# A change to a kernel

A Trainium2 kernel in Tile. Each change is traced through the code before it is run; then its result is given, and at the end why.

## The inputs

From the reference program:

~~~python
D_MODEL = 2048
BATCH = 1
SEQ = 256
DEPTH = 1
CHUNK = 64
Q_BLOCK = 128
EPS = 1e-6
MIX_WIDTH = D_MODEL
N_GROUPS = 4
GROUP_WIDTH = MIX_WIDTH // N_GROUPS
CONV_WIDTH = 3
POOL_WINDOWS = (2, 4, 8, 16)
POOL_GROUP_DIM = GROUP_WIDTH // len(POOL_WINDOWS)
GLA_HEADS = 4
GLA_VALUE_DIM = GROUP_WIDTH // GLA_HEADS
GLA_KEY_DIM = GLA_VALUE_DIM // 2
GLA_RANK = 16
GLA_TAU = 16.0
FOX_HEADS = 4
FOX_HEAD_DIM = GROUP_WIDTH // FOX_HEADS
FOX_GATE_BIAS = 3.0
D_FF = -(-8 * D_MODEL // (3 * 256)) * 256
IN_SPLITS = (
    GROUP_WIDTH, GROUP_WIDTH, GROUP_WIDTH,
    GROUP_WIDTH,
    GLA_HEADS * GLA_KEY_DIM, GLA_HEADS * GLA_KEY_DIM, GROUP_WIDTH, GROUP_WIDTH, GLA_RANK,
    GROUP_WIDTH, GROUP_WIDTH, GROUP_WIDTH, FOX_HEADS,
)
IN_COLS = sum(IN_SPLITS)
kernel_name = 'hybrid_conv_pool_gla_fox_trunk'
_first_inputs = setup_inputs
_narrow_inputs = setup_inputs
~~~

The reference program's inputs, by name, type and shape:

~~~text
x: float32 [1, 256, 2048]
norm_mix_g: float32 [1, 2048]
w_in: float32 [1, 2048, 5140]
conv_w: float32 [1, 3, 1, 512]
pool_w: float32 [1, 4, 128, 128]
pool_scale: float32 [1, 512]
gla_w_decay: float32 [1, 16, 256]
gla_b_decay: float32 [1, 256]
gla_out_g: float32 [1, 128]
fox_q_g: float32 [1, 128]
fox_k_g: float32 [1, 128]
fox_b_f: float32 [1, 4]
w_out: float32 [1, 2048, 2048]
norm_ffn_g: float32 [1, 2048]
w_gate: float32 [1, 2048, 5632]
w_up: float32 [1, 2048, 5632]
w_down: float32 [1, 5632, 2048]
~~~

## The kernel

This version passes the check below.

~~~python
from contextlib import ExitStack
import numpy as np
import concourse.bass as bass
import concourse.tile as tile
from concourse import mybir
from concourse._compat import with_exitstack
F32 = mybir.dt.float32
BF16 = mybir.dt.bfloat16
F32R = mybir.dt.float32r
U8 = mybir.dt.uint8
AF = mybir.ActivationFunctionType
ALU = mybir.AluOpType
AX = mybir.AxisListType
P = 128
T = 256
D = 2048
KT = D // P
FF = 5632
FT = FF // P
EPS = 1e-6
LOOK = 3
AHEAD = 200
WARM = 10
LEVELS = (32, 16, 8, 4, 2, 1)
CB, CC, CH, PU = 0, 512, 1024, 1536
GQ, GK, GV, GG, GA = 2048, 2304, 2560, 3072, 3584
FQ, FK, FV, FGATE = 3600, 4112, 4624, 5136
P_G1, P_G2, P_CONV, P_PSC, P_BDEC, P_OUTG, P_FQG, P_FKG, P_BF = 0, 16, 32, 44, 48, 50, 51, 52, 53
NPAR = 54
C_ID, C_ONE, C_CAUS, C_RST, C_CNT, NCON = 0, 128, 384, 640, 896, 960
def shape_constants():
    c = np.zeros((P, NCON), np.float32)
    i = np.arange(P)
    s, t = i[:, None], i[None, :]
    c[:, C_ID:C_ID + P] = s == t
    c[:, C_ONE:C_ONE + T] = 1.0
    c[:, C_CAUS + P:C_CAUS + T] = np.where(t <= s, 0.0, -1e30)
    c[:, C_RST:C_RST + T] = (np.arange(T) % 64) != 0
    for g in range(4):
        n = 2 << g
        c[:, C_CNT + 16 * g:C_CNT + 16 * (g + 1)] = np.float32(1.0) / np.minimum(np.arange(16) + 1, n).astype(np.float32)
    m = [(s // (2 * h) == t // (2 * h)) & (s // h != t // h) for h in LEVELS]
    m.append((s < 64) & (t >= 64))
    return c, np.stack(m, axis=1).astype(np.float32)
@with_exitstack
def trunk_kernel(ctx: ExitStack, tc: tile.TileContext, a, out):
    nc = tc.nc
    V, S, PE = nc.vector, nc.scalar, nc.tensor
    keep = ctx.enter_context(tc.tile_pool(name="keep", bufs=1))
    wpool = ctx.enter_context(tc.tile_pool(name="wpool", bufs=4))
    ev = ctx.enter_context(tc.tile_pool(name="ev", bufs=2))
    psA = ctx.enter_context(tc.tile_pool(name="psA", bufs=6, space=bass.MemoryType.PSUM))
    psM = ctx.enter_context(tc.tile_pool(name="psM", bufs=2, space=bass.MemoryType.PSUM))
    def acc():
        return psA.tile([P, 512], F32, name="acc")
    def misc():
        return psM.tile([P, 512], F32, name="misc")
    xT = keep.tile([P, KT, T], F32, name="xT")
    par = keep.tile([P, NPAR], F32, name="par")
    con = keep.tile([P, NCON], F32, name="con")
    u = keep.tile([P, KT, 2, T], F32R, name="u")
    rb = keep.tile([P, T], F32, name="rb")
    rcol = keep.tile([P, 2], F32, name="rcol")
    mixer = ExitStack()
    mx = mixer.enter_context(tc.tile_pool(name="mx", bufs=1))
    k4 = mixer.enter_context(tc.tile_pool(name="k4", bufs=7))
    k2 = mixer.enter_context(tc.tile_pool(name="k2", bufs=2))
    msk = mx.tile([P, 7, P], U8, name="msk")
    wdec = mx.tile([16, T], F32, name="wdec")
    poolw = mx.tile([P, 4, P], F32, name="poolw")
    y = mx.tile([P, KT, 2, T], F32R, name="y")
    wsm = y[:, 0:4].rearrange("p a b t -> p (a b t)").rearrange("p (k c) -> p k c", k=KT)
    wsm_raw = k2.tile([P, KT, 20], F32, name="wsm_raw", tag="ar", bufs=2)
    ident = con[:, C_ID:C_ID + P]
    ones = con[:, C_ONE:C_ONE + P]
    staged = {}
    issued = [0]
    total = a["wall"].shape[0]
    def stage_through(n, ahead=AHEAD, parts=1):
        while issued[0] <= min(n, total - 1):
            i = issued[0]
            raw = wpool.tile([P, 1024], F32, name="raw", bufs=3)
            hi = wpool.tile([P, 1024], F32R, name="hi")
            lo = wpool.tile([P, 1024], F32R, name="lo")
            with tc.high_priority(offset=ahead):
                for q in range(parts):
                    c = slice(q * 1024 // parts, (q + 1) * 1024 // parts)
                    nc.sync.dma_start(out=raw[:, c], in_=a["wall"][i][:, c])
                    S.copy(out=hi[:, c], in_=raw[:, c])
                    V.tensor_tensor(out=lo[:, c], in0=raw[:, c], in1=hi[:, c].bitcast(F32), op=ALU.subtract)
            staged[i] = (hi, lo)
            issued[0] += 1
    tasks = []
    used = [0]
    def side(n):
        while n > 0 and tasks:
            try:
                next(tasks[0])
                n -= 1
            except StopIteration:
                tasks.pop(0)
    def next_chunk():
        i = used[0]
        used[0] += 1
        stage_through(i + LOOK)
        return staged.pop(i)
    def block_fm(rhs, order, steps=0, tail=False):
        b = [acc(), acc()]
        n = len(order)
        for c0 in range(0, n, 4):
            hi, lo = next_chunk()
            hi = hi.rearrange("p (k c) -> p k c", k=4)
            lo = lo.rearrange("p (k c) -> p k c", k=4)
            for kk in range(4):
                k = order[c0 + kk]
                first, last = c0 + kk == 0, c0 + kk == n - 1
                if tail:
                    continue
                for m in range(2):
                    cs = slice(m * P, (m + 1) * P)
                    def whole():
                        PE.matmul(b[m], lhsT=hi[:, kk, cs], rhs=rhs[:, k], start=first, stop=last)
                    def rest():
                        PE.matmul(b[m][:, T:], lhsT=lo[:, kk, cs], rhs=rhs[:, k, 0], start=False, stop=False,
                                  skip_group_check=True)
                    for f in (whole, rest) if first else (rest, whole):
                        f()
            if tail:
                turns = [(kk, m) for kk in range(4) for m in range(2)]
                if c0 + 4 == n:
                    turns = [(kk, m) for m in range(2) for kk in range(4)]
                for kk, m in turns:
                    k = order[c0 + kk]
                    cs = slice(m * P, (m + 1) * P)
                    o = b[m][:, :T]
                    PE.matmul(o, lhsT=hi[:, kk, cs], rhs=rhs[:, k, 0], start=c0 + kk == 0, stop=False)
                    PE.matmul(o, lhsT=hi[:, kk, cs], rhs=rhs[:, k, 1], start=False, stop=False)
                    PE.matmul(o, lhsT=lo[:, kk, cs], rhs=rhs[:, k, 0], start=False, stop=c0 + kk == n - 1)
            side(steps)
        return b
    def block_lead():
        b = [acc(), acc()]
        for k0 in range(0, KT, 2):
            if k0 % 4 == 0:
                hi, lo = [v.rearrange("p (k c) -> p k c", k=4) for v in next_chunk()]
            def whole():
                for k in (k0, k0 + 1):
                    for m in range(2):
                        PE.matmul(b[m], lhsT=hi[:, k % 4, m * P:(m + 1) * P], rhs=u[:, k], start=k == 0,
                                  stop=k == KT - 1)
            def rest():
                for k in (k0, k0 + 1):
                    for m in range(2):
                        PE.matmul(b[m][:, T:], lhsT=lo[:, k % 4, m * P:(m + 1) * P], rhs=u[:, k, 0], start=False,
                                  stop=False, skip_group_check=True)
            end = k0 + 2 == KT
            for f in (rest, whole) if end else (whole, rest):
                f()
        return b
    def block_tm(steps=0):
        b = [acc(), acc()]
        for c0 in range(0, KT, 2):
            hi, lo = next_chunk()
            hi = hi.rearrange("p (k c) -> p k c", k=2)
            lo = lo.rearrange("p (k c) -> p k c", k=2)
            for kk in range(2):
                k = c0 + kk
                for t in range(2):
                    ts = slice(t * P, (t + 1) * P)
                    PE.matmul(b[t], lhsT=u[:, k, 0, ts], rhs=hi[:, kk], start=k == 0, stop=False)
                    PE.matmul(b[t], lhsT=u[:, k, 1, ts], rhs=hi[:, kk], start=False, stop=False)
                    PE.matmul(b[t], lhsT=u[:, k, 0, ts], rhs=lo[:, kk], start=False, stop=k == KT - 1)
            side(steps)
        return b
    def halves(bank):
        t1 = ev.tile([P, T], F32, name="t1")
        S.copy(out=t1, in_=bank[:, T:])
        t2 = ev.tile([P, T], F32, name="t2")
        V.tensor_tensor(out=t2, in0=bank[:, :T], in1=t1, op=ALU.add)
        return t2
    def split_into(dst, src):
        S.copy(out=dst[:, 0], in_=src)
        V.tensor_tensor(out=dst[:, 1], in0=src, in1=dst[:, 0].bitcast(F32), op=ALU.subtract)
    def split_scaled(dst, src, scale):
        S.activation(out=dst[:, 0], in_=src, func=AF.Copy, scale=scale)
        V.scalar_tensor_tensor(out=dst[:, 1], in0=src, scalar=scale, in1=dst[:, 0].bitcast(F32),
                               op0=ALU.mult, op1=ALU.subtract)
    def rsqrt_of(dst, src, pool, mul, n):
        v = pool.tile([P, n], F32, name=f"rs_v{n}")
        V.tensor_scalar(out=v, in0=src, scalar1=mul, scalar2=EPS, op0=ALU.mult, op1=ALU.add)
        r = pool.tile([P, n], F32, name=f"rs_r{n}")
        S.activation(out=r, in_=v, func=AF.Sqrt)
        V.reciprocal(out=r, in_=r)
        q = pool.tile([P, n], F32, name=f"rs_q{n}")
        V.tensor_tensor(out=q, in0=r, in1=r, op=ALU.mult)
        V.tensor_tensor(out=q, in0=q, in1=v, op=ALU.mult)
        V.tensor_scalar(out=q, in0=q, scalar1=-0.5, scalar2=1.5, op0=ALU.mult, op1=ALU.add)
        V.tensor_tensor(out=dst, in0=r, in1=q, op=ALU.mult)
    def token_rstd(sq):
        ps = misc()
        for t in range(2):
            PE.matmul(ps[:, t:t + 1], lhsT=sq[:, t * P:(t + 1) * P], rhs=con[:, C_ONE:C_ONE + 1], start=True, stop=True)
        rsqrt_of(rcol, ps[:, 0:2], ev, 1.0 / D, 2)
        yield
        yield
        ps2 = misc()
        for t in range(2):
            dg = ev.tile([P, P], F32, name="dg")
            V.tensor_scalar(out=dg, in0=ident, scalar1=rcol[:, t:t + 1], scalar2=None, op0=ALU.mult)
            PE.matmul(ps2[:, t * P:(t + 1) * P], lhsT=ones, rhs=dg, start=True, stop=True)
        S.copy(out=rb, in_=ps2[:, :T])
        yield
    first = tc.high_priority(offset=1000)
    first.__enter__()
    idle = k2.tile([P, 512], BF16, name="idle", tag="ee", bufs=1)
    V.memset(idle, 0.0)
    S.copy(out=rcol, in_=idle[:, 0:2])
    warm = misc()
    for i in range(WARM):
        PE.matmul(warm, lhsT=idle[:, 0:P], rhs=idle, start=True, stop=True)
    def split_u(k):
        g = par[:, P_G1 + k:P_G1 + k + 1]
        S.activation(out=u[:, k, 0], in_=xT[:, k], func=AF.Copy, scale=g)
        V.scalar_tensor_tensor(out=u[:, k, 1], in0=xT[:, k], scalar=g, in1=u[:, k, 0].bitcast(F32),
                               op0=ALU.mult, op1=ALU.subtract)
    nc.scalar.dma_start(out=par, in_=a["par"])
    V.memset(wsm.bitcast(F32), 0.0)
    for j in range(4):
        for h in (0, 2):
            ks = slice(4 * j + h, 4 * j + h + 2)
            nc.sync.dma_start(out=xT[:, ks], in_=a["xT"][:, ks])
            if h == 0:
                stage_through(j, 0, 2)
            split_u(4 * j + h)
            split_u(4 * j + h + 1)
    nc.sync.dma_start(out=wsm_raw, in_=a["wsm"])
    first.__exit__(None, None, None)
    nc.sync.dma_start(out=con, in_=a["con"])
    nc.sync.dma_start(out=wdec, in_=a["wdec"])
    msk_raw = k4.tile([P, 7, P], F32, name="msk_raw", tag="k4")
    nc.sync.dma_start(out=msk_raw, in_=a["msk"])
    nc.sync.dma_start(out=poolw, in_=a["poolw"])
    sq = mx.tile([P, T], F32, name="sq")
    bs = acc()
    def first_norm():
        for j in range(4):
            part = k4.tile([P, 4, T], F32, name="sqp", tag="k4")
            S.activation(out=part, in_=xT[:, 4 * j:4 * j + 4], func=AF.Square)
            if j == 0:
                total_sq = part
            else:
                V.tensor_tensor(out=total_sq, in0=total_sq, in1=part, op=ALU.add)
            yield
        half = total_sq[:, 0:2]
        V.tensor_tensor(out=half, in0=half, in1=total_sq[:, 2:4], op=ALU.add)
        V.tensor_tensor(out=sq, in0=half[:, 0], in1=half[:, 1], op=ALU.add)
    def split_small():
        for c, w, s0 in ((0, 16, 0), (32, 4, 16)):
            S.copy(out=wsm[:, :, c:c + w], in_=wsm_raw[:, :, s0:s0 + w])
            V.tensor_tensor(out=wsm[:, :, 64 + c:64 + c + w], in0=wsm_raw[:, :, s0:s0 + w],
                            in1=wsm[:, :, c:c + w].bitcast(F32), op=ALU.subtract)
    def log_sigmoid(m, e, part, shape):
        S.activation(out=e, in_=e, func=AF.Exp, scale=-1.0)
        yield
        z = k2.tile(shape, F32, name="lsz", tag="qe", bufs=2)[part]
        V.tensor_scalar(out=z, in0=e, scalar1=2.0, scalar2=None, op0=ALU.add)
        w = k2.tile(shape, F32, name="lsw", tag="ke", bufs=2)[part]
        V.reciprocal(out=w, in_=z)
        yield
        yield
        yield
        yield
        V.tensor_tensor(out=z, in0=e, in1=w, op=ALU.mult)
        V.tensor_tensor(out=w, in0=z, in1=z, op=ALU.mult)
        yield
        V.tensor_scalar(out=e, in0=w, scalar1=1.0 / 13, scalar2=None, op0=ALU.mult)
        for c in (11, 9, 7, 5, 3):
            V.scalar_tensor_tensor(out=e, in0=e, scalar=1.0 / c, in1=w, op0=ALU.add, op1=ALU.mult)
            yield
        V.scalar_tensor_tensor(out=e, in0=e, scalar=1.0, in1=z, op0=ALU.add, op1=ALU.mult)
        V.scalar_tensor_tensor(out=m, in0=e, scalar=-2.0, in1=m, op0=ALU.mult, op1=ALU.add)
        yield
    gqT = k2.tile([P, 2, T], F32, name="gqT", bufs=1)
    gkT = k2.tile([P, 2, T], F32, name="gkT", bufs=1)
    cum = k2.tile([P, 2, T], F32, name="cum", bufs=1)
    pt = [k2.tile([P, 4, P], F32, name=f"pt{i}", bufs=1) for i in range(3)]
    fcum = mx.tile([36, T], F32, name="fcum")
    fmin = mx.tile([36, T], F32, name="fmin")
    fe = mx.tile([36, T], F32, name="fe")
    fhl = [mx.tile([36, T], F32R, name=f"fhl{i}") for i in range(2)]
    sel = mx.tile([36, 512], F32R, name="sel")
    fcol = mx.tile([P, 2, 4], F32, name="fcol")
    fsel = slice(32, 36)
    def gates():
        t1 = k2.tile([36, 512], F32, name="sm1", tag="qe", bufs=2)
        S.copy(out=t1, in_=bs[64:100])
        t2 = k2.tile([36, 512], F32, name="sm2", tag="ke", bufs=2)
        V.tensor_tensor(out=t2, in0=bs[0:36], in1=t1, op=ALU.add)
        z = k2.tile([36, T], F32, name="smz", tag="qe", bufs=2)
        V.tensor_tensor(out=z, in0=t2[:, :T], in1=t2[:, T:], op=ALU.add)
        V.tensor_tensor(out=z, in0=z, in1=rb[0:36], op=ALU.mult)
        yield
        fs = slice(32, 36)
        bf = par[fs, P_BF:P_BF + 1]
        V.tensor_scalar(out=fmin[fs], in0=z[fs], scalar1=bf, scalar2=0.0, op0=ALU.add, op1=ALU.min)
        S.activation(out=fe[fs], in_=z[fs], func=AF.Abs, bias=bf)
        ps = misc()
        for f in range(2):
            PE.matmul(ps[:, f * T:(f + 1) * T], lhsT=wdec[:, f * P:(f + 1) * P], rhs=z[0:16], start=True, stop=True)
        m = k2.tile([P, 2, T], F32, name="gm", tag="ar", bufs=2)
        e = k2.tile([P, 2, T], F32, name="ge", tag="ee", bufs=1)
        for f in range(2):
            bd = par[:, P_BDEC + f:P_BDEC + f + 1]
            pf = ps[:, f * T:(f + 1) * T]
            V.tensor_scalar(out=m[:, f], in0=pf, scalar1=bd, scalar2=0.0, op0=ALU.add, op1=ALU.min)
            S.activation(out=e[:, f], in_=pf, func=AF.Abs, bias=bd)
        yield
        yield from log_sigmoid(m, e, slice(0, P), [P, 2, T])
        for f in range(2):
            V.tensor_tensor_scan(out=cum[:, f], data0=con[:, C_RST:C_RST + T], data1=m[:, f], initial=0.0,
                                 op0=ALU.mult, op1=ALU.add)
        yield
    def forget():
        fs = slice(32, 36)
        yield from log_sigmoid(fmin[fs], fe[fs], fs, [36, T])
        V.tensor_tensor_scan(out=fcum[fs], data0=con[fs, C_ONE:C_ONE + T], data1=fmin[fs], initial=0.0,
                             op0=ALU.mult, op1=ALU.add)
        V.tensor_scalar(out=sel[fs].rearrange("p (h q) -> p h q", h=4),
                        in0=ident[fs, 32:36, None].broadcast_to([4, 4, P]), scalar1=-1.0, scalar2=None, op0=ALU.mult)
        V.tensor_copy(out=fhl[0][fs], in_=fcum[fs])
        V.tensor_tensor(out=fhl[1][fs], in0=fcum[fs], in1=fhl[0][fs].bitcast(F32), op=ALU.subtract)
        yield
        yield
        ps = misc()
        for t in range(2):
            PE.transpose(out=ps[:, t * 4:t * 4 + 4], in_=fcum[fs, t * P:(t + 1) * P], identity=ident[fs, 32:36])
        V.tensor_copy(out=fcol.rearrange("p t h -> p (t h)"), in_=ps[:, 0:8])
        yield
    def scores(qe, ke, pairs):
        banks = [misc(), misc()]
        for n, (st, tt) in enumerate(pairs):
            for h in range(4):
                b = slice(64 * (h % 2), 64 * (h % 2) + 64)
                c = 2 * n + h // 2
                PE.matmul(banks[h % 2][:, c * P:(c + 1) * P], lhsT=ke[b, h // 2, st * P:(st + 1) * P],
                          rhs=qe[b, h // 2, tt * P:(tt + 1) * P], start=True, stop=True)
        return [x[:, :2 * len(pairs) * P].rearrange("p (c t) -> p c t", t=P) for x in banks]
    def gla():
        V.tensor_copy(out=msk, in_=msk_raw)
        a64 = None
        args = [(gqT, gkT)]
        for li in range(9):
            if li < 8:
                ar = k2.tile([P, 2, T], F32, name="ar", bufs=2)
                if li < 6:
                    h = LEVELS[li]
                    cv = cum.rearrange("p f (n two h) -> p (f n) two h", two=2, h=h)
                    av = ar.rearrange("p f (n two h) -> p (f n) two h", two=2, h=h)
                    ref = cv[:, :, 0, h - 1:h].broadcast_to([P, T // h, h])
                    V.tensor_tensor(out=av[:, :, 0], in0=ref, in1=cv[:, :, 0], op=ALU.subtract)
                    V.tensor_tensor(out=av[:, :, 1], in0=cv[:, :, 1], in1=ref, op=ALU.subtract)
                else:
                    cv = cum.rearrange("p f (c t) -> p f c t", c=4)
                    av = ar.rearrange("p f (c t) -> p f c t", c=4)
                    def last(c):
                        return cv[:, :, c, 63:64].broadcast_to([P, 2, 64])
                    if li == 6:
                        for c in (0, 2):
                            V.tensor_tensor(out=av[:, :, c], in0=last(c), in1=cv[:, :, c], op=ALU.subtract)
                            V.tensor_copy(out=av[:, :, c + 1], in_=cv[:, :, c + 1])
                        a64 = av
                    else:
                        V.tensor_tensor(out=av[:, :, 0], in0=a64[:, :, 0], in1=last(1), op=ALU.add)
                        V.tensor_tensor(out=av[:, :, 1], in0=last(1), in1=cv[:, :, 1], op=ALU.subtract)
                        V.tensor_copy(out=av[:, :, 2], in_=cv[:, :, 2])
                        V.tensor_tensor(out=av[:, :, 3], in0=cv[:, :, 3], in1=last(2), op=ALU.add)
                yield
                ee = k2.tile([P, 2, T], F32, name="ee", bufs=1)
                S.activation(out=ee, in_=ar, func=AF.Exp, scale=1.0 / 16)
                qe = k2.tile([P, 2, T], F32, name="qe", bufs=2)
                V.tensor_tensor(out=qe, in0=gqT, in1=ee, op=ALU.mult)
                yield
                ke = k2.tile([P, 2, T], F32, name="ke", bufs=2)
                V.tensor_tensor(out=ke, in0=gkT, in1=ee, op=ALU.mult)
                args.append((qe, ke))
                yield
            if li == 1:
                yield
                yield
            qa, ka = args.pop(0)
            if li < 8:
                for ps, dst in zip(scores(qa, ka, ((0, 0), (1, 1))), pt):
                    if li == 0:
                        V.tensor_tensor(out=dst, in0=ps, in1=ident[:, None, :].broadcast_to([P, 4, P]), op=ALU.mult)
                    else:
                        V.copy_predicated(out=dst, mask=msk[:, li - 1][:, None, :].broadcast_to([P, 4, P]), data=ps)
                    yield
            else:
                for ps, e in zip(scores(qa, ka, ((0, 1),)), range(2)):
                    S.copy(out=pt[2][:, 2 * e:2 * e + 2], in_=ps)
                yield
    def head_rstd(dst, src, n):
        s2 = k2.tile([P, n, P], F32, name="hsq", tag="ar", bufs=2)
        S.activation(out=s2, in_=src, func=AF.Square)
        V.tensor_reduce(out=dst, in_=s2, axis=AX.X, op=ALU.add)
    def gla_out(gv, sgg):
        ob = k4.tile([P, 2, 4, P], F32, name="ob", tag="k4")
        ss = mx.tile([P, 8], F32, name="gss")
        for t in range(2):
            ps = misc()
            for h in range(4):
                o = ps[:, h * P:(h + 1) * P]
                vs = slice(h * P, (h + 1) * P)
                if t == 0:
                    PE.matmul(o, lhsT=pt[h % 2][:, h // 2], rhs=gv[:, 0, vs], start=True, stop=True)
                else:
                    PE.matmul(o, lhsT=pt[2][:, 2 * (h % 2) + h // 2], rhs=gv[:, 0, vs], start=True, stop=False)
                    PE.matmul(o, lhsT=pt[h % 2][:, 2 + h // 2], rhs=gv[:, 1, vs], start=False, stop=True)
            S.copy(out=ob[:, t], in_=ps.rearrange("p (h v) -> p h v", h=4))
            head_rstd(ss[:, 4 * t:4 * t + 4], ob[:, t], 4)
            yield
        rs = mx.tile([P, 8], F32, name="grs")
        rsqrt_of(rs, ss, mx, 1.0 / P, 8)
        yield
        obv = ob.rearrange("p t h v -> p (t h) v")
        V.tensor_tensor(out=sgg, in0=sgg, in1=obv, op=ALU.mult)
        yield
        V.tensor_tensor(out=obv, in0=sgg, in1=rs[:, :, None].broadcast_to([P, 8, P]), op=ALU.mult)
        yield
        yield
        yield
        yield
        og = par[:, P_OUTG:P_OUTG + 1]
        for h in range(4):
            ps = misc()
            for t in range(2):
                PE.transpose(out=ps[:, t * P:(t + 1) * P], in_=ob[:, t, h], identity=ident)
            split_scaled(y[:, 8 + h], ps[:, :T], og)
            yield
    def fox_qk(qk, qkT):
        ss = mx.tile([P, 16], F32, name="fss")
        for i in range(4):
            head_rstd(ss[:, 4 * i:4 * i + 4], qk[i // 2][:, i % 2].rearrange("p (h d) -> p h d", h=4), 4)
            yield
        rs = mx.tile([P, 16], F32, name="frs")
        rsqrt_of(rs, ss, mx, 1.0 / P, 16)
        yield
        for i in range(2):
            qn = k4.tile([P, 8, P], F32, name="qn", tag="k4")
            V.tensor_tensor(out=qn, in0=qk[i].rearrange("p t (h d) -> p (t h) d", h=4),
                            in1=rs[:, 8 * i:8 * i + 8, None].broadcast_to([P, 8, P]), op=ALU.mult)
            yield
            yield
            yield
            qT = k4.tile([P, 4, T], F32, name="qT", tag="k4")
            g = par[:, P_FQG + i:P_FQG + i + 1]
            for h in range(4):
                ps = misc()
                for t in range(2):
                    PE.transpose(out=ps[:, t * P:(t + 1) * P], in_=qn[:, t * 4 + h], identity=ident)
                if i == 0:
                    V.tensor_scalar(out=qT[:, h], in0=ps[:, :T], scalar1=g, scalar2=float(P) ** -0.5,
                                    op0=ALU.mult, op1=ALU.mult)
                else:
                    S.activation(out=qT[:, h], in_=ps[:, :T], func=AF.Copy, scale=g)
                yield
            qkT.append(qT)
    def fox(qkT, fv):
        qT, kT = qkT
        mxv = mx.tile([P, 2, 4], F32, name="mxv")
        sm = mx.tile([P, 2, 4], F32, name="sm")
        fs = slice(32, 36)
        fb = k4.tile([P, 4, T], F32, name="fb", tag="k4")
        for e in range(2):
            ps = misc()
            for h in (2 * e, 2 * e + 1):
                for i in range(2):
                    PE.matmul(ps[:, (h % 2) * T:(h % 2 + 1) * T], lhsT=sel[fs, h * P:(h + 1) * P], rhs=fhl[i][fs],
                              start=i == 0, stop=i == 1)
            S.copy(out=fb[:, 2 * e:2 * e + 2], in_=ps.rearrange("p (h s) -> p h s", h=2))
            yield
        pr = []
        caus = con[:, None, C_CAUS + P:C_CAUS + T].broadcast_to([P, 4, P])
        for t in range(2):
            n = (t + 1) * P
            if t:
                lg = k4.tile([P, 4, n], F32, name="lg1", tag="k4")
            else:
                lg = k2.tile([P, 4, n], F32, name="lg0", tag="ke", bufs=2)
            V.tensor_tensor(out=lg[:, :, t * P:], in0=fb[:, :, t * P:n], in1=caus, op=ALU.add)
            if t:
                V.tensor_copy(out=lg[:, :, :P], in_=fb[:, :, :P])
            yield
            for h in range(4):
                ps = misc()
                PE.matmul(ps[:, :n], lhsT=qT[:, h, t * P:(t + 1) * P], rhs=kT[:, h, :n], start=True, stop=True)
                V.scalar_tensor_tensor(out=lg[:, h], in0=ps[:, :n], scalar=fcol[:, t, h:h + 1], in1=lg[:, h],
                                       op0=ALU.add, op1=ALU.add)
                yield
            V.tensor_reduce(out=mxv[:, t], in_=lg, axis=AX.X, op=ALU.max)
            yield
            yield
            V.tensor_tensor(out=lg, in0=lg, in1=mxv[:, t, :, None].broadcast_to([P, 4, n]), op=ALU.subtract)
            S.activation(out=lg, in_=lg, func=AF.Exp)
            yield
            yield
            V.tensor_reduce(out=sm[:, t], in_=lg, axis=AX.X, op=ALU.add)
            V.reciprocal(out=sm[:, t], in_=sm[:, t])
            yield
            yield
            V.tensor_tensor(out=lg, in0=lg, in1=sm[:, t, :, None].broadcast_to([P, 4, n]), op=ALU.mult)
            pr.append(lg)
            yield
            yield
        yield
        pT0 = k4.tile([P, 4, T], F32, name="pT0", tag="k4")
        pT1 = k2.tile([P, 4, P], F32, name="pT1", tag="qe", bufs=2)
        for h in range(5):
            if h < 4:
                ps = misc()
                PE.transpose(out=ps[:, 0:P], in_=pr[0][:, h], identity=ident)
                PE.transpose(out=ps[:, P:2 * P], in_=pr[1][:, h, 0:P], identity=ident)
                PE.transpose(out=ps[:, 2 * P:3 * P], in_=pr[1][:, h, P:], identity=ident)
                S.copy(out=pT0[:, h], in_=ps[:, :T])
                S.copy(out=pT1[:, h], in_=ps[:, T:T + P])
                yield
            if h:
                ps = misc()
                hs = slice((h - 1) * P, h * P)
                PE.matmul(ps[:, 0:T], lhsT=fv[:, 0, hs], rhs=pT0[:, h - 1], start=True, stop=False)
                PE.matmul(ps[:, P:T], lhsT=fv[:, 1, hs], rhs=pT1[:, h - 1], start=False, stop=True)
                split_into(y[:, 11 + h], ps[:, :T])
                yield
    def pool(pp):
        src = pp
        dfs = []
        for i in range(5):
            if i < 4:
                s = k4.tile([P, 4, 16 + T], F32, name="ps", tag="k4")
                d = 1 << i
                nc.gpsimd.memset(s[:, i:, 0:16], 0.0)
                nc.gpsimd.tensor_tensor(out=s[:, i:, 16:], in0=src[:, i:, 16:], in1=src[:, i:, 16 - d:16 + T - d],
                                        op=ALU.add)
                yield
                src = s
                df = k2.tile([P, T], F32, name="df", tag="ar", bufs=2)
                V.scalar_tensor_tensor(out=df[:, 16:], in0=s[:, i, 32:], scalar=1.0 / (2 * d), in1=pp[:, i, 32:],
                                       op0=ALU.mult, op1=ALU.subtract)
                V.tensor_tensor(out=df[:, :16], in0=s[:, i, 16:32], in1=con[:, C_CNT + 16 * i:C_CNT + 16 * i + 16],
                                op=ALU.mult)
                V.tensor_tensor(out=df[:, :16], in0=df[:, :16], in1=pp[:, i, 16:32], op=ALU.subtract)
                dfs.append(df)
                yield
            if i:
                ps = misc()
                PE.matmul(ps[:, :T], lhsT=poolw[:, i - 1], rhs=dfs[i - 1], start=True, stop=True)
                split_scaled(y[:, 3 + i], ps[:, :T], par[:, P_PSC + i - 1:P_PSC + i])
                yield
    every = list(range(KT))
    def fm(dst, steps, lead=False):
        b = block_lead() if lead else block_fm(u, every, steps)
        def finish():
            for m in range(2):
                V.tensor_tensor(out=dst[m], in0=halves(b[m]), in1=rb, op=ALU.mult)
        if lead:
            return finish
        finish()
    def tm(name, steps, func=AF.Copy):
        d = k4.tile([P, 2, 512], F32, name=name, tag="k4")
        b = block_tm(steps)
        for t in range(2):
            S.activation(out=d[:, t], in_=b[t], func=func, scale=rcol[:, t:t + 1])
        return d
    later = fm([gqT[:, m] for m in range(2)], 0, True)
    def finish_gq():
        yield from first_norm()
        split_small()
        yield from token_rstd(sq)
        later()
        V.tensor_scalar(out=gqT, in0=gqT, scalar1=0.125, scalar2=None, op0=ALU.mult)
        yield
    def small():
        for k in range(KT):
            PE.matmul(bs, lhsT=wsm[:, k], rhs=u[:, k], start=k == 0, stop=k == KT - 1)
        yield
    tasks.append(finish_gq())
    tasks.append(small())
    tasks.append(gates())
    fm([gkT[:, m] for m in range(2)], 2)
    tasks.append(gla())
    gv = tm("gv", 2)
    sgg = tm("sgg", 2, AF.Silu)
    tasks.append(gla_out(gv, sgg.rearrange("p t (h v) -> p (t h) v", h=4)))
    tasks.append(forget())
    fq = tm("fq", 2)
    fk = tm("fk", 2)
    qkT = []
    tasks.append(fox_qk((fq, fk), qkT))
    fv = tm("fv", 2)
    tasks.append(fox(qkT, fv))
    pp = k4.tile([P, 4, 16 + T], F32, name="pp", tag="k4")
    V.memset(pp[:, :, 0:16], 0.0)
    for j in range(2):
        fm([pp[:, 2 * j + m, 16:] for m in range(2)], 2)
    tasks.append(pool(pp))
    cu = k4.tile([P, 4, 2 + T], F32, name="cu", tag="k4")
    V.memset(cu[:, :, 0:2], 0.0)
    for j in range(2):
        fm([cu[:, 2 * j + m, 2:] for m in range(2)], 2)
    for j in range(2):
        hb = k2.tile([P, 2, T], F32, name="hb", tag="ar", bufs=2)
        hb = [hb[:, m] for m in range(2)]
        fm(hb, 2)
        for m in range(2):
            V.tensor_tensor(out=cu[:, 2 * j + m, 2:], in0=cu[:, 2 * j + m, 2:], in1=hb[m], op=ALU.mult)
    cy = k4.tile([P, 4, T], F32, name="cy", tag="k4")
    def conv():
        for i in range(4):
            def wj(j):
                return par[:, P_CONV + 4 * j + i:P_CONV + 4 * j + i + 1]
            V.tensor_scalar(out=cy[:, i], in0=cu[:, i, 2:], scalar1=wj(2), scalar2=None, op0=ALU.mult)
            for j in range(2):
                V.scalar_tensor_tensor(out=cy[:, i], in0=cu[:, i, j:j + T], scalar=wj(j), in1=cy[:, i],
                                       op0=ALU.mult, op1=ALU.add)
                yield
    tasks.insert(0, conv())
    for j in range(2):
        hb = k2.tile([P, 2, T], F32, name="hb", tag="ar", bufs=2)
        hb = [hb[:, m] for m in range(2)]
        fm(hb, 4)
        for m in range(2):
            i = 2 * j + m
            V.tensor_tensor(out=cy[:, i], in0=cy[:, i], in1=hb[m], op=ALU.mult)
            split_into(y[:, i], cy[:, i])
    side(10 ** 6)
    order = list(range(8, 16)) + list(range(4, 8)) + list(range(4))
    for j in range(KT // 2):
        b = block_fm(y, order)
        for m in range(2):
            i = 2 * j + m
            t2 = halves(b[m])
            V.tensor_tensor(out=xT[:, i], in0=t2, in1=xT[:, i], op=ALU.add)
            split_scaled(u[:, i], xT[:, i], par[:, P_G2 + i:P_G2 + i + 1])
            s1 = k2.tile([P, T], F32, name="s1", tag="ar", bufs=2) if i else sq
            nc.gpsimd.tensor_tensor(out=s1, in0=xT[:, i], in1=xT[:, i], op=ALU.mult)
            if i:
                nc.gpsimd.tensor_tensor(out=sq, in0=sq, in1=s1, op=ALU.add)
    mixer.close()
    ffn = ctx.enter_context(tc.tile_pool(name="ffn", bufs=1))
    hT = ffn.tile([P, FT, 2, T], F32R, name="hT")
    def finish_h(j, b):
        gt = halves(b[0])
        V.tensor_tensor(out=gt, in0=gt, in1=rb, op=ALU.mult)
        S.activation(out=gt, in_=gt, func=AF.Silu)
        up = halves(b[1])
        V.tensor_tensor(out=up, in0=up, in1=rb, op=ALU.mult)
        V.tensor_tensor(out=up, in0=up, in1=gt, op=ALU.mult)
        split_into(hT[:, j], up)
        yield
    for j in range(FT):
        if j == 0:
            early = block_fm(u, every)
            tasks += [token_rstd(sq), finish_h(0, early)]
        else:
            tasks.append(finish_h(j, block_fm(u, every, 2)))
            if j > 1:
                side(10)
    side(10)
    for j in range(KT // 2):
        tail = j == KT // 2 - 1
        b = block_fm(hT, list(range(FT)), tail=tail)
        for m in range(2):
            i = 2 * j + m
            t2 = ev.tile([P, T], F32, name="t2") if tail else halves(b[m])
            V.tensor_tensor(out=t2, in0=b[m][:, :T] if tail else t2, in1=xT[:, i], op=ALU.add)
            nc.sync.dma_start(out=out[i * P:(i + 1) * P], in_=t2)
def pack_columns(w, groups, per):
    rows = w.shape[0]
    parts = []
    for cols in groups:
        v = np.concatenate([w[:, lo:hi] for lo, hi in cols], axis=1)
        v = v.reshape(rows // (per * P), per, P, v.shape[1]).transpose(0, 2, 1, 3)
        parts.append(v.reshape(v.shape[0], P, -1))
    return parts
def lay_out(inputs):
    f = {k: np.asarray(v) for k, v in inputs.items()}
    w_in, w_out, w_down = f["w_in"][0], f["w_out"][0], f["w_down"][0]
    w_gu = np.concatenate([f["w_gate"][0], f["w_up"][0]], axis=1)
    a = {}
    a["xT"] = f["x"][0].T.reshape(KT, P, T).transpose(1, 0, 2)
    par = np.zeros((P, NPAR), np.float32)
    par[:, P_G1:P_G1 + KT] = f["norm_mix_g"][0].reshape(KT, P).T
    par[:, P_G2:P_G2 + KT] = f["norm_ffn_g"][0].reshape(KT, P).T
    par[:, P_CONV:P_CONV + 12] = f["conv_w"][0].reshape(12, P).T
    par[:, P_PSC:P_PSC + 4] = f["pool_scale"][0].reshape(4, P).T
    par[:, P_BDEC:P_BDEC + 2] = f["gla_b_decay"][0].reshape(2, P).T
    par[:, P_OUTG] = f["gla_out_g"][0]
    par[:, P_FQG] = f["fox_q_g"][0]
    par[:, P_FKG] = f["fox_k_g"][0]
    par[32:36, P_BF] = f["fox_b_f"][0]
    a["par"] = par
    a["con"], a["msk"] = shape_constants()
    a["wdec"] = f["gla_w_decay"][0]
    a["poolw"] = f["pool_w"][0].transpose(1, 0, 2)
    small = np.concatenate([w_in[:, GA:GA + 16], w_in[:, FGATE:FGATE + 4]], axis=1)
    a["wsm"] = small.reshape(KT, P, 20).transpose(1, 0, 2)
    def wide(c0, n=1):
        return [[(c0 + 256 * i, c0 + 256 * (i + 1))] for i in range(n)]
    parts = pack_columns(w_in, wide(GQ) + wide(GK), 4)
    parts += pack_columns(w_in, [[(c, c + 512)] for c in (GV, GG, FQ, FK, FV)], 2)
    parts += pack_columns(w_in, wide(PU, 2) + wide(CC, 2) + wide(CH, 2) + wide(CB, 2), 4)
    rows = np.concatenate([w_out[1024:], w_out[512:1024], w_out[:512]], axis=0)
    parts += pack_columns(rows, wide(0, 8), 4)
    parts += pack_columns(w_gu, [[(j * P, (j + 1) * P), (FF + j * P, FF + (j + 1) * P)] for j in range(FT)], 4)
    parts += pack_columns(w_down, wide(0, 8), 4)
    a["wall"] = np.concatenate(parts, axis=0)
    return {k: np.ascontiguousarray(v) for k, v in a.items()}
def kernel(**inputs):
    import concourse.bacc as bacc
    from concourse.bass_utils import run_bass_kernel_spmd
    arrays = lay_out(inputs)
    nc = bacc.Bacc("TRN2", target_bir_lowering=False, num_devices=1)
    a = {k: nc.dram_tensor("in_" + k, v.shape, mybir.dt.from_np(v.dtype), kind="ExternalInput").ap()
         for k, v in arrays.items()}
    out = nc.dram_tensor("out_T", (D, T), F32, kind="ExternalOutput").ap()
    with tile.TileContext(nc) as tc:
        trunk_kernel(tc, a, out)
    r = run_bass_kernel_spmd(nc, [{"in_" + k: v for k, v in arrays.items()}], core_ids=[0])
    return np.ascontiguousarray(r.results[0]["out_T"].T)[None]
~~~

## The check

Each version is built for the chip and then run in the instruction-level simulator with its race detector on. The run must end, and the outputs must be finite and agree with the reference within bounds. A version can fail by a data race, a semaphore race, a deadlock, NaN or inf, wrong values, a read of memory that it has not written, or a refusal by the build. The simulator fills memory that was never written with NaN and refuses most reads of bytes that still belong to an earlier tile. Tile gives a tile its slot at its first write; tiles of one tag take their slots in the order in which the code first writes them, while other ready work may be reordered; a deadlock over slots is found when the kernel is built.

## Change 1, to the kernel above

~~~diff
--- before.py
+++ after.py
@@ -79,7 +79,7 @@
     def stage_through(n, ahead=AHEAD, parts=1):
         while issued[0] <= min(n, total - 1):
             i = issued[0]
-            raw = wpool.tile([P, 1024], F32, name="raw", bufs=3)
+            raw = wpool.tile([P, 1024], F32, name="raw", bufs=4)
             hi = wpool.tile([P, 1024], F32R, name="hi")
             lo = wpool.tile([P, 1024], F32R, name="lo")
             with tc.high_priority(offset=ahead):
@@ -90,15 +90,15 @@
                     V.tensor_tensor(out=lo[:, c], in0=raw[:, c], in1=hi[:, c].bitcast(F32), op=ALU.subtract)
             staged[i] = (hi, lo)
             issued[0] += 1
-    tasks = []
+    tasks, others = [], []
     used = [0]
-    def side(n):
-        while n > 0 and tasks:
+    def side(n, queue=tasks):
+        while n > 0 and queue:
             try:
-                next(tasks[0])
+                next(queue[0])
                 n -= 1
             except StopIteration:
-                tasks.pop(0)
+                queue.pop(0)
     def next_chunk():
         i = used[0]
         used[0] += 1
@@ -137,6 +137,7 @@
                     PE.matmul(o, lhsT=hi[:, kk, cs], rhs=rhs[:, k, 1], start=False, stop=False)
                     PE.matmul(o, lhsT=lo[:, kk, cs], rhs=rhs[:, k, 0], start=False, stop=c0 + kk == n - 1)
             side(steps)
+            side(1, others)
         return b
     def block_lead():
         b = [acc(), acc()]
@@ -171,6 +172,7 @@
                     PE.matmul(b[t], lhsT=u[:, k, 1, ts], rhs=hi[:, kk], start=False, stop=False)
                     PE.matmul(b[t], lhsT=u[:, k, 0, ts], rhs=lo[:, kk], start=False, stop=k == KT - 1)
             side(steps)
+            side(1, others)
         return b
     def halves(bank):
         t1 = ev.tile([P, T], F32, name="t1")
@@ -234,12 +236,11 @@
             split_u(4 * j + h)
             split_u(4 * j + h + 1)
     nc.sync.dma_start(out=wsm_raw, in_=a["wsm"])
+    stage_through(4, 0)
+    nc.sync.dma_start(out=con, in_=a["con"])
+    stage_through(6, 0)
+    nc.sync.dma_start(out=wdec, in_=a["wdec"])
     first.__exit__(None, None, None)
-    nc.sync.dma_start(out=con, in_=a["con"])
-    nc.sync.dma_start(out=wdec, in_=a["wdec"])
-    msk_raw = k4.tile([P, 7, P], F32, name="msk_raw", tag="k4")
-    nc.sync.dma_start(out=msk_raw, in_=a["msk"])
-    nc.sync.dma_start(out=poolw, in_=a["poolw"])
     sq = mx.tile([P, T], F32, name="sq")
     bs = acc()
     def first_norm():
@@ -430,6 +431,7 @@
         yield
         yield
         yield
+        yield
         og = par[:, P_OUTG:P_OUTG + 1]
         for h in range(4):
             ps = misc()
@@ -538,9 +540,9 @@
             if i < 4:
                 s = k4.tile([P, 4, 16 + T], F32, name="ps", tag="k4")
                 d = 1 << i
-                nc.gpsimd.memset(s[:, i:, 0:16], 0.0)
-                nc.gpsimd.tensor_tensor(out=s[:, i:, 16:], in0=src[:, i:, 16:], in1=src[:, i:, 16 - d:16 + T - d],
-                                        op=ALU.add)
+                V.memset(s[:, i:, 0:16], 0.0)
+                V.tensor_tensor(out=s[:, i:, 16:], in0=src[:, i:, 16:], in1=src[:, i:, 16 - d:16 + T - d],
+                                op=ALU.add)
                 yield
                 src = s
                 df = k2.tile([P, T], F32, name="df", tag="ar", bufs=2)
@@ -587,22 +589,25 @@
     tasks.append(small())
     tasks.append(gates())
     fm([gkT[:, m] for m in range(2)], 2)
+    msk_raw = k4.tile([P, 7, P], F32, name="msk_raw", tag="k4")
+    nc.sync.dma_start(out=msk_raw, in_=a["msk"])
     tasks.append(gla())
     gv = tm("gv", 2)
     sgg = tm("sgg", 2, AF.Silu)
     tasks.append(gla_out(gv, sgg.rearrange("p t (h v) -> p (t h) v", h=4)))
     tasks.append(forget())
     fq = tm("fq", 2)
-    fk = tm("fk", 2)
+    fk = tm("fk", 3)
     qkT = []
     tasks.append(fox_qk((fq, fk), qkT))
     fv = tm("fv", 2)
+    nc.sync.dma_start(out=poolw, in_=a["poolw"])
     tasks.append(fox(qkT, fv))
     pp = k4.tile([P, 4, 16 + T], F32, name="pp", tag="k4")
     V.memset(pp[:, :, 0:16], 0.0)
     for j in range(2):
         fm([pp[:, 2 * j + m, 16:] for m in range(2)], 2)
-    tasks.append(pool(pp))
+    others.append(pool(pp))
     cu = k4.tile([P, 4, 2 + T], F32, name="cu", tag="k4")
     V.memset(cu[:, :, 0:2], 0.0)
     for j in range(2):
@@ -623,7 +628,7 @@
                 V.scalar_tensor_tensor(out=cy[:, i], in0=cu[:, i, j:j + T], scalar=wj(j), in1=cy[:, i],
                                        op0=ALU.mult, op1=ALU.add)
                 yield
-    tasks.insert(0, conv())
+    others.append(conv())
     for j in range(2):
         hb = k2.tile([P, 2, T], F32, name="hb", tag="ar", bufs=2)
         hb = [hb[:, m] for m in range(2)]
@@ -633,6 +638,7 @@
             V.tensor_tensor(out=cy[:, i], in0=cy[:, i], in1=hb[m], op=ALU.mult)
             split_into(y[:, i], cy[:, i])
     side(10 ** 6)
+    side(10 ** 6, others)
     order = list(range(8, 16)) + list(range(4, 8)) + list(range(4))
     for j in range(KT // 2):
         b = block_fm(y, order)
~~~

### Trace

1. The hunks in order:
 - `raw` goes from 3 to 4 buffers in `wpool`.
 - A second list `others` appears, and `side` takes a `queue` argument.
 - `block_fm` and `block_tm` call `side(1, others)` once per chunk.
 - `stage_through(4, 0)` and `stage_through(6, 0)` are traced before the first block, and the `con` and `wdec` DMAs move inside the priority region.
 - `msk_raw` (tag `k4`) and its DMA move to after the `gkT` block; the `poolw` DMA moves to after `fv`.
 - `gla_out` gains one yield, and `fk` uses 3 steps per chunk.
 - The pool memset and adds move from GpSimd to Vector.
 - `pool(pp)` and `conv()` go on `others`, drained by `side(10 ** 6, others)`.

2. Space, since `raw` adds 4096 B. All figures are bytes per partition.
 - `keep`: 16384+224+3840+32768+1024+32 = 54272.
 - `wpool`: 3 tags × 4 × 4096 = 49152.
 - `ev`: 2 × (1024+1024+512+96) = 5312.
 - `mx`: `msk` 896, `wdec` 1024, `poolw` 2048, `y` 32768, `sq` 1024, `fcum`/`fmin`/`fe` 3072, `fhl` 2048, `sel` 2048, small ones 576, giving 45504.
 - `k4`: 7 × 4352 = 30464.
 - `k2`: `ar` 4096, `ee` 2048, `qe` 4096, `ke` 4096, `gqT`/`gkT`/`cum` 6144, `pt` 6144, giving 26624.
 - The sum is 211328. The Trainium skill's SBUF page gives about 208 KiB usable, so it fits by about 1,500. With `ffn`, 108736 + 90112 = 198848 also fits.

3. Early staging. Chunks 0..3 fill the four `hi`/`lo` slots. Does chunk 4, traced before `block_lead`, lock up? Its slot comes from chunk 0, released by matmuls that need only `hi`, `lo`, `u` and an `acc` bank. `hi`, `lo` and `u` are written by instructions ahead of chunk 4, and none of those matmuls reads chunk 4..6. `raw` of chunk 4 needs only the copy and subtract of chunk 0. `next_chunk` at i=0..3 stages nothing new, and at i=4 it stages 7. No cycle here.

4. Moved loads. `con` is first read in `token_rstd` and `wdec` in `gates`, both traced later. `msk_raw` is written before `tasks.append(gla())`, whose first line copies it. `poolw` is loaded before `pool` is appended. Writers precede readers everywhere.

5. Is `cy` complete when it is multiplied? `pool` has 2+3+3+3+1 = 12 yields; CC and CH give 4 blocks × 4 chunks = 16 calls, so it is exhausted. `conv` has 8 yields. CB block 0 gives 4 calls, which finish `cy[:, 0]` and `cy[:, 1]`; block 1 gives 4 more, which finish 2 and 3. Each is done just before `in0=cy[:, i]`. This closes.

6. Main queue yields: `finish_gq` 8, `small` 1, `gates` 15, `gla` 8×5+2+1 = 43, `gla_out` 2+1+1+5+4 = 13, `forget` 15, `fox_qk` 4+1+14 = 19, `fox` 37. The running sums are 8, 9, 24, 67, 80, 95, 114, 151. Steps given: `gkT` 8, `gv` 16, `sgg` 16, `fq` 16, `fk` 24, `fv` 16, PU 16, which makes 112. So `gla_out` is complete exactly at the end of `fk` (80), and two steps of `fox_qk` remain when CC begins.

7. `k4` slots (7) up to CC. After `fv`, live are `fq`, `fk`, `fv`. `pp` is memset, 4 live. During PU, `qn`(0) enters at 5 and `fq` leaves. Then `qT` enters and `qn`(0) leaves, `qn`(1) enters and `fk` leaves, `kT` enters. At the end of PU live are `fv`, `pp`, `qT`, `qn`(1), `kT`: 5. `V.memset(cu[:, :, 0:2], 0.0)` makes 6.

8. CC, chunk by chunk.
 - Chunk 1: `fox_qk` takes steps 18 and 19, after which `qn`(1) can go. Pool step 1 writes `s0`. Live: `fv`, `pp`, `qT`, `kT`, `cu`, `s0` = 6.
 - Chunk 2: `fox` step 1 writes `fb`. Live = 7. Pool step 2 writes `df`, which is tag `ar`.
 - Chunk 3: `fox` steps 3 and 4 put `lg0` in `k2`, tag `ke`. Pool step 3 reaches i=1 and first writes `s1`, an eighth tile.

9. Could any of the seven be released before `s1` is written, by work that may be reordered ahead?
 - `s0`: `in0=src[:, i:, 16:]` of the very add that writes `s1` reads it. No.
 - `pp`: `in1=pp[:, i, 32:]` for i=1..3 reads it beside `s1` and later sums. No.
 - `fb`: its last readers write `lg1`, which is `k4` and is first written after `s1` in tag order. No.
 - `qT` and `kT`: the t=1 logits of the four heads pass through the two `misc` banks, each freed by its add into `lg[:, h]` of that same `lg1`. No.
 - `fv`: it is read beside `pT0`, again `k4` and later still. No.
 - `cu`: it is read by `conv`, whose output `cy` is a later `k4` tile. No.
 Every release lies behind `s1` itself or a tile queued behind it. That is a closed cycle.

10. Does it hang on the exact step count? Suppose `fb` came after `s1`. Then `fv`, `pp`, `qT`, `kT`, `cu`, `s1`, `fb` are seven, and `s2` needs an eighth while reading `s1`. For `lg1` to be written first, it would itself need a slot beside `fb`. So a small miscount does not free it. As a cross-check, before the change the peak was `fv`, `pp`, `qT`, `kT`, `cu`, `fb`, `lg1` = 7, exactly the `bufs=7`, with the pool sums traced only after `fox` ended.

11. Remaining places. Pool's Vector adds read and write SBUF fp32 on all 128 partitions, which is legal. Tag `ar` holds at most two `df` tiles, and `hb` first appears after pool's 12 steps. Neither adds an earlier fault.

12. Weighing: space, staging order and the `cy` count all close. The `k4` demand of eight live tiles against seven slots does not, and it holds on every schedule because first writes keep tag order. The forecast is a slot deadlock at pool's second sum, found while the kernel is built.

Verdict before the run: it deadlocks (chance of passing: 3 in 100).

### Result

The version deadlocked.

~~~text
DeadlockException: Deadlock detected!
Tile ps_1854 (needed by I-1855, InstMemset from kernel.py::543) is waiting for a slot of tag 'k4' of pool 'k4' (bufs=7); all of that tag's slots are held by cu_1749, fb_1810, fv_1320, pp_1497, ps_1783, qT_1611, qT_1730.
Tile t2_2263 (needed by I-2264, InstTensorTensor from kernel.py::181) is waiting for a slot of tag 't2' (without tag= or offset=, a tile's tag is its name) of pool 'ev' (bufs=2); all of that tag's slots are held by t2_2147, t2_2152.
Tile t1_2409 (needed by I-2410, InstTensorCopy from kernel.py::179) is waiting for a slot of tag 't1' (without tag= or offset=, a tile's tag is its name) of pool 'ev' (bufs=2); all of that tag's slots are held by t1_2261, t1_2266.
Tile acc_2538 (needed by I-2546, InstMatmult from kernel.py::122) is waiting for a slot of tag 'acc' (without tag= or offset=, a tile's tag is its name) of pool 'psA' (bufs=6); all of that tag's slots are held by acc_2158, acc_2159, acc_2275, acc_2276, acc_2426, acc_2427.
Tile hi_2563 (needed by I-2566, InstTensorCopy from kernel.py::89) is waiting for a slot of tag 'hi' (without tag= or offset=, a tile's tag is its name) of pool 'wpool' (bufs=4); all of that tag's slots are held by hi_2453, hi_2476, hi_2500, hi_2541.
Tile raw_2670 (needed by I-2673, InstDMACopy from kernel.py::88) is waiting for a slot of tag 'raw' (without tag= or offset=, a tile's tag is its name) of pool 'wpool' (bufs=4); all of that tag's slots are held by raw_2562, raw_2584, raw_2606, raw_2648.
If the tiles on a line above must be live at the same time, raise bufs= for their tag or give some of them another tag.
  line 732, in kernel: with tile.TileContext(nc) as tc:
~~~

## Trying a fix

Step 9 of the trace found this fault. The message's `ps_1854` is `s1`, refused while `cu_1749`, `fb_1810`, `fv_1320`, `pp_1497`, `ps_1783`, `qT_1611` and `qT_1730` hold all 7 slots. One repair is to supply an eighth slot of 4352 B, paid for by letting `poolw` and `sel` reuse finished `gqT` and `gkT`.

~~~diff
--- before.py
+++ after.py
@@ -64,9 +64,8 @@
     mixer = ExitStack()
     mx = mixer.enter_context(tc.tile_pool(name="mx", bufs=1))
-    k4 = mixer.enter_context(tc.tile_pool(name="k4", bufs=7))
+    k4 = mixer.enter_context(tc.tile_pool(name="k4", bufs=8))
     k2 = mixer.enter_context(tc.tile_pool(name="k2", bufs=2))
     msk = mx.tile([P, 7, P], U8, name="msk")
     wdec = mx.tile([16, T], F32, name="wdec")
-    poolw = mx.tile([P, 4, P], F32, name="poolw")
     y = mx.tile([P, KT, 2, T], F32R, name="y")
     wsm = y[:, 0:4].rearrange("p a b t -> p (a b t)").rearrange("p (k c) -> p k c", k=KT)
@@ -290,5 +289,5 @@
     fe = mx.tile([36, T], F32, name="fe")
     fhl = [mx.tile([36, T], F32R, name=f"fhl{i}") for i in range(2)]
-    sel = mx.tile([36, 512], F32R, name="sel")
+    sel = k2.tile([36, 512], F32R, name="sel", tag="gkT", bufs=1)
     fcol = mx.tile([P, 2, 4], F32, name="fcol")
     fsel = slice(32, 36)
@@ -602,4 +601,5 @@
     tasks.append(fox_qk((fq, fk), qkT))
     fv = tm("fv", 2)
+    poolw = k2.tile([P, 4, P], F32, name="poolw", tag="gqT", bufs=1)
     nc.sync.dma_start(out=poolw, in_=a["poolw"])
     tasks.append(fox(qkT, fv))
~~~

With eight slots `s1` and `s2` each fit. `lg1` fills the eighth at CC/CH chunk 9 and lets `fb` go before `s3`; `cy` arrives after `pp` and the sums have gone. Both reused slots are last read in `gla`, traced before `sel` and `poolw` are written. Space becomes 211328 + 4352 - 4096 = 211584 of about 212992 bytes. The main risks are that thin margin and a later deadlock the first one hid. Chance of passing: 85 in 100.

The patched version passed the check.

The run confirms that eight `k4` slots carry pool beside `fox`, that the space suffices and that both reused slots pass; it does not test each hunk alone, and the patched version was not run on a chip. The patch cures the fault for the check and keeps the second queue. An eighth slot was not the only possible repair: the message also names another tag for some of the tiles. It gives up a little freedom: the `poolw` load now waits for the last use of `gqT`, and the first write of `sel` for that of `gkT`.

## Why change 1 failed

The rule is the check's own: tiles of one tag take their slots in the order in which the code first writes them, so once every slot is held by a tile whose last reader waits for the refused tile or for one behind it in that tag, none can give way. Before the change `tasks.append(pool(pp))` stood behind `fox` in one queue, so the second sum was traced only after the last reads of `fb`, both `qT` and `fv`.

On a chip. The build stops while the instructions are being ordered, so no program exists and nothing reaches a chip.

The trace in hindsight. The trace found the real cause. Steps 8 and 9 decided it, and they hold: the holders they list are those the build printed.

The patched version keeps the early staging and four `raw` buffers and passes, which settles the staging order. At 211584 B by the same sum, a little above step 2's total, it also bears out that the space was enough.

To carry over. When a change makes work that allocates from a shared tag run beside other work on that tag, as when a generator moves to a second task queue, list the live tiles of that tag chunk by chunk against `bufs`. Where the next tile finds every slot held, ask whether each holder's last reader needs that tile or a later one of the same tag, itself or through the work it waits for.
